# A change to a kernel

A Trainium2 kernel in raw Bass. Each change is traced through the code before it is run; then its result is given, and at the end why.

## The inputs

From the reference program:

~~~python
D_MODEL = 1024
BATCH = 1
SEQ = 512
DEPTH = 1
RWKV_HEADS = 8
RWKV_HEAD = 64
RWKV_W = RWKV_HEADS * RWKV_HEAD
DIFF_HEADS = 4
DIFF_QK = 64
DIFF_V = 2 * DIFF_QK
DIFF_W = DIFF_HEADS * DIFF_V
MIX_W = RWKV_W + DIFF_W
DECAY_LORA = 64
ICLR_LORA = 64
GATE_LORA = 160
RWKV_COLS = [RWKV_W, RWKV_W, RWKV_W, DECAY_LORA, ICLR_LORA, GATE_LORA]
SHIFT_COLS = sum(RWKV_COLS)
DIFF_COLS = [DIFF_HEADS * 2 * DIFF_QK, DIFF_HEADS * 2 * DIFF_QK, DIFF_W]
PROJ_W = SHIFT_COLS + sum(DIFF_COLS)
D_FF = 2816
FFN_RES = 0.5
Q_BLOCK = 128
NORM_EPS = 1e-6
GN_EPS = 64e-5
SUBLN_EPS = 1e-5
_first_inputs = first_inputs
_narrow_inputs = first_inputs
GRID_W = 64
CTX_LEN = 256
D_CONV = 1024
CONV_WIDTH = 31
N_HEADS = 8
QK_NOPE = 128
QK_ROPE = 64
V_DIM = 128
Q_LORA = 384
KV_LORA = 256
ROPE_THETA = 10000.0
ATTN_SCALE = (QK_NOPE + QK_ROPE) ** -0.5
D_FF_2 = ((8 * D_MODEL // 3 + 255) // 256) * 256
EPS = 1e-6
_OFF_Q = 2 * D_CONV
_OFF_KV = _OFF_Q + Q_LORA
_OFF_KR = _OFF_KV + KV_LORA
def setup_inputs(seed=0):
    out = dict(first_inputs(seed))
    for name, value in second_inputs(seed + 1).items():
        if name != "x":
            out[name + "_2"] = value
    for name, value in third_inputs(seed + 2).items():
        if name != "x":
            out[name + "_3"] = value
    return out
def setup_inputs(seed=0):
    import zlib
    import numpy as np
    out = dict(_drawn_inputs(seed))
    spreads = {}
    factors = {'g_q_2': 3.362,
     'g_kv_2': 3.874,
     'ln1_g_3': 2.697,
     'p_3': 5.81,
     'ln1_b_3': 6.504,
     'ple_gate_w_3': 8.0,
     'ple_proj_w_3': 5.798}
    for name, (base, spread) in spreads.items():
        noise = np.random.default_rng([zlib.crc32(name.encode()), seed]).standard_normal(out[name].shape)
        drawn = base * np.exp(spread * noise) if base else spread * noise
        out[name] = __import__('jax').numpy.asarray(drawn.astype(out[name].dtype))
    for name, factor in factors.items():
        out[name] = (out[name] * factor).astype(out[name].dtype)
    return out
~~~

## The kernel

This version passes the check below. Parts that the changes do not touch are left out, as marked.

~~~python
import itertools
from contextlib import ExitStack, contextmanager
import concourse.bass as bass
from concourse import mybir
F32 = mybir.dt.float32
F32R = mybir.dt.float32r
ALU = mybir.AluOpType
ACT = mybir.ActivationFunctionType
AX = mybir.AxisListType
P = 128
SEQ = 512
TT = SEQ // P
CTX = 256
KEYS = CTX + SEQ
D = 1024
DT = D // P
# ... lines 17 to 32 left out
VEC_COLS = [
    ("ffn1_pre_g", 8), ("ffn1_post_g", 8), ("mix_pre_g", 8), ("mix_post_g", 8),
    ("shift_mu", 15), ("w0", 4), ("a0", 4), ("k_k", 4), ("k_a", 4), ("r_k", 4),
    ("gn_w", 4), ("gn_b", 4), ("subln", 1), ("ffn2_pre_g", 8), ("ffn2_post_g", 8), ("lam", 4),
# ... lines 37 to 41 left out
VEC = {}
NVEC = 0
for _name, _n in VEC_COLS:
# ... lines 45 to 51 stand in the diff
class Kit:
    pass
class Pieces:
    def __init__(self, first, rest):
        self.first, self.rest = first, rest
# ... lines 57 to 67 left out
    first = SEM_SETS[_uses[0] % 2]
# ... lines 69 to 77 left out
def macro(nc, first=None, counted=True):
    first = first or MACRO_SETS[_uses[1] % 2]
# ... lines 80 to 83 left out
        def sem(name):
            s = ctx.enter_context(nc.semaphore(f"{name}_{used[0]}", first + used[0]))
            used[0] += 1
            assert first + used[0] <= (MACRO_SETS + SEM_SETS)[1 + (first >= 150)]
            return s
        m.sem = sem
# ... lines 90 to 97 left out
def col(k, name, i=0):
    c = VEC[name] + i
    return k.vecs[:, c:c + 1]
def mat(k, name):
    return k.mats[:, MAT[name], :]
# ... lines 103 to 106 left out
def keep_busy(k, pe, bank, n, cols=slice(0, SEQ)):
    moving = k.mats[:, 0:4, :].rearrange("p m n -> p (m n)")
    for _ in range(n):
        pe.matmul(k.ps[:, bank, cols], mat(k, "ones"), moving[:, cols], start=True, stop=True)
# ... lines 111 to 122 left out
def next_hi(k, act, c):
    act.wait_ge(k.chunk_done, c + 1)
    make_hi(k, act, c + SPLIT)
def next_lo(k, dve, c):
    make_lo(k, dve, c + SPLIT)
# ... lines 128 to 132 left out
def linear(k, n, unroll, entries, evac_act, evac_dve, banks=4, sems=(), pool=None, credits=()):
    g0 = k.chunk
    k.chunk += n
    with stage(k.nc, "acc_free", *sems) as (block, acc_free, *more):
        S = Kit()
        S.acc_free = acc_free
        S.more = more
# ... lines 140 to 181 left out
def dense(k, n_out, kt, h, evac_act, evac_dve, sems=(), banks=4, pool=None, credits=()):
# ... lines 183 to 197 left out
    linear(k, n_out * per, unroll, entries, wrap(evac_act), wrap(evac_dve), banks, sems, pool,
# ... lines 199 to 201 left out
class Background:
    def __init__(self, k, ctx, n, h, banks, evac_act, evac_dve, first=104):
        self.k, self.n, self.h, self.banks = k, n, h, banks
        self.evac_act, self.evac_dve = evac_act, evac_dve
        self.g0, self.at = k.chunk, 0
        k.chunk += n
        self.left, self.passed = (ctx.enter_context(k.nc.semaphore(name, first + i))
                                  for i, name in enumerate(("background_left", "background_passed")))
    def gaps(self, *counts):
        out = []
        for c in counts:
            end = min(8 * self.n, self.at + c)
# ... lines 214 to 224 left out
    def pe(self, pe, gap):
        for s in gap:
            i, t = s // 8, s % 8
            if t == 0:
                pe.wait_ge(self.k.split_ready, self.g0 + i + 1)
                if i >= len(self.banks):
                    pe.wait_ge(self.left, i - len(self.banks) + 1)
# ... lines 232 to 239 left out
    def dve(self, dve, gap):
        for i in self.ended(gap):
            next_lo(self.k, dve, self.g0 + i)
            self.evac_dve(dve, i, self)
# ... lines 244 to 252 left out
    def dve(self, dve, gap):
        pass
# ... lines 255 to 258 left out
def norm(k, src, nt, n, width, eps, gain, dst, shift=None, center=False, scale_x=None):
# ... lines 260 to 262 left out
    with ExitStack() as ctx:
        sq = ctx.enter_context(k.nc.sbuf_tensor(k.name("sq"), [P, 2, n], F32))
# ... lines 265 to 270 left out
        def _(pe):
# ... lines 272 to 275 left out
            for t in range(nt):
                pe.wait_ge(sq_ready, t + 1)
# ... lines 278 to 280 left out
        def _(act):
# ... lines 282 to 284 left out
            for t in range(nt):
                if t >= 2:
                    act.wait_ge(sq_used, t - 1)
                if center:
                    act.wait_ge(centred, t + 1)
                act.activation(sq[:, t % 2, :], src[:, t, :], ACT.Square).then_inc(sq_ready, 1)
            act.wait_ge(sq_used, nt)
            act.activation(rstd[:, 1, :], total, ACT.Ln, bias=k.eps[eps], scale=1.0 / width)               .then_inc(log_ready, 1)
            act.wait_ge(log_ready, 1)
            act.activation(rstd[:, 0, :], rstd[:, 1, :], ACT.Exp, scale=-0.5).then_inc(rstd_ready, 1)
# ... lines 295 to 299 left out
        def _(dve):
            if center:
                dve.wait_ge(mean_ready, 2)
                for t in range(nt):
                    dve.tensor_tensor(src[:, t, :], src[:, t, :], rstd[:, 0, :],
                                      ALU.subtract).then_inc(centred, 1)
            dve.wait_ge(rstd_ready, 1)
# ... lines 307 to 383 left out
        self.k, self.x, self.gain, self.h, self.sq, self.tmp, self.rs = k, x, gain, h, sq, tmp, rs
        self.bank = bank
        self.hi, self.lo, self.sq_ready = m.sem("feed_hi"), m.sem("feed_lo"), m.sem("feed_sq_ready")
# ... lines 387 to 397 left out
        act.activation(self.rs, self.tmp, ACT.Exp, scale=-0.5).then_inc(self.rs_ready, 1)
# ... lines 399 to 430 left out
        self.bank = bank
        self.hi, self.lo, self.sq_ready = m.sem("half_hi"), m.sem("half_lo"), m.sem("half_sq_ready")
# ... lines 433 to 447 left out
        act.activation(self.rs, self.tmp, ACT.Exp, scale=-0.5).then_inc(self.rs_ready, 1)
# ... lines 449 to 474 left out
    def pe_lead(self, pe, g0, outs, between=None):
# ... lines 476 to 501 left out
    def __init__(self, k, m, x, sq, tmp, rs, bank, eps=1e-6):
        self.k, self.x, self.sq, self.tmp, self.rs, self.bank, self.eps = k, x, sq, tmp, rs, bank, eps
        self.sq_ready, self.sq_used = m.sem("factor_sq_ready"), m.sem("factor_sq_used")
# ... lines 505 to 514 left out
        act.activation(self.rs, self.tmp, ACT.Exp, scale=-0.5).then_inc(self.rs_ready, 1)
# ... lines 516 to 540 left out
        self.g0 = k.chunk
        k.chunk += 2 * FFT
        self.gated, self.silu, self.upped = m.sem("gated"), m.sem("silu_ready"), m.sem("upped")
# ... lines 544 to 577 left out
    def dve(self, dve):
        k, rs = self.k, self.feed.rs
        self.feed.dve_ready(dve, self.g0)
        dve.wait_ge(self.feed.rs_ready, 1)
        for i in range(2 * FFT):
            h = i // 2
            if i >= self.feed.chunks:
                next_lo(k, dve, self.g0 + i)
            if i % 2 == 0:
                dve.tensor_tensor(self.sg[:, h % 2, :], k.ps[:, i % 4, :], rs, ALU.mult).then_inc(self.gated, 1)
                if h:
                    self.dve_low(dve, h - 1)
            else:
                dve.tensor_tensor(self.up[:, h % 2, :], k.ps[:, i % 4, :], rs, ALU.mult).then_inc(self.upped, 1)
                dve.wait_ge(self.silu, h + 1)
                dve.wait_ge(self.upped, h + 1)
                dve.tensor_tensor(self.up[:, h % 2, :], self.sg[:, h % 2, :], self.up[:, h % 2, :], ALU.mult)\
                   .then_inc(self.prod, 1)
        self.dve_low(dve, FFT - 1)
# ... lines 597 to 619 left out
    def dve(self, dve, i):
        k, j = self.k, i - 1
        if j < 0 or j >= len(self.tiles):
            return
        f = self.tiles[j]
        if j == 0:
            dve.wait_ge(self.c_ready, 1)
        dve.wait_ge(self.landed[j % 2], 16 * (j // 2 + 1))
        junk = k.ps[:, 6:8, :].rearrange("p a n -> p (a n)")
        if j:
            dve.wait_ge(self.used, self.sums(j))
        if f < 16:
            dve.scalar_tensor_tensor(junk, self.ring[:, j % 2, :], 1.0, self.rows[:, D:2 * D], ALU.mult, ALU.mult,
                                     accum_out=k.mod_c[:, f:f + 1]).then_inc(self.used, 1)
            dve.wait_ge(self.used, self.sums(j) + 1)
        dve.scalar_tensor_tensor(junk, self.ring[:, j % 2, :], 1.0, self.rows[:, 0:D], ALU.mult, ALU.mult,
                                 accum_out=k.mod_x[:, f:f + 1]).then_inc(self.used, 1)
class Normed:
    def __init__(self, k, m, kt, src, gain, x, y, sq, acc, tmp, a, bank, lead=None, src_ready=None,
                 free=(), mod=None):
        self.k, self.kt, self.src, self.gain, self.x, self.y = k, kt, src, gain, x, y
        self.sq, self.acc, self.tmp, self.a, self.bank = sq, acc, tmp, a, bank
        self.lead, self.src_ready, self.free, self.mod = lead, src_ready, free, mod
        self.per = (kt + 7) // 8
        self.g0 = k.chunk
# ... lines 645 to 680 left out
    def act(self, act):
        k = self.k
        last = DT * self.per - 1
# ... lines 684 to 705 left out
        act.activation(self.a, self.tmp, ACT.Exp, scale=-0.5).then_inc(self.a_ready, 1)
# ... lines 707 to 715 left out
    def dve(self, dve):
        for i in range(DT * self.per):
            next_lo(self.k, dve, self.g0 + i)
            if self.mod:
                self.mod.dve(dve, i)
            if i % self.per == 0 and i:
                self.dve_sum(dve, i // self.per - 1)
# ... lines 723 to 862 left out
    def dve(self, dve):
        for i in range(self.cut):
            next_lo(self.k, dve, self.g0 + i)
            self.mod.dve(dve, i)
            if i % self.per == 0 and i:
                self.dve_sum(dve, i // self.per - 1)
        self.dve_sum(dve, self.split - 1)
        for i in range(self.cut, self.n):
            self.mod.dve(dve, i)
# ... lines 872 to 901 left out
        self.g0 = k.chunk
        k.chunk += SHIFTED
        self.left, self.late_ready, self.mixed = m.sem("left_bank"), m.sem("late_ready"), m.sem("mixed")
# ... lines 905 to 936 left out
    def dve(self, dve):
        k, rs = self.k, self.feed.rs
        self.feed.dve_ready(dve, self.g0)
        dve.wait_ge(self.feed.rs_ready, 1)
        for i in range(SHIFTED):
            if i >= self.feed.chunks:
                next_lo(k, dve, self.g0 + i)
            if i >= 2:
                dve.wait_ge(self.mixed, i - 1)
            dve.tensor_tensor(self.pj[:, i % 2, :], k.ps[:, i % 4, :], rs, ALU.mult).then_inc(self.left, 1)
            if i:
                self.dve_mix(dve, i - 1)
        self.dve_mix(dve, SHIFTED - 1)
# ... lines 950 to 998 left out
class DiffAttention:
    JOBS = [(h, i) for h in range(4) for i in range(TT)]
    STEPS = 2 * len(JOBS) + 2
# ... lines 1002 to 1010 left out
    def gaps(self, *counts):
        out = []
        for c in counts:
            end = min(self.STEPS, self.at + c)
# ... lines 1015 to 1052 left out
    def dve(self, dve, gap):
        k, s, st = self.k, self.s, self.st
        for step in gap:
            n = step // 2
            if n >= len(self.JOBS):
                continue
            w = (self.JOBS[n][1] + 1) * P
            if step % 2 == 0:
                e = slice(2 * (n % 2), 2 * (n % 2) + 2)
                dve.wait_ge(self.scores_ready, n + 1)
                dve.tensor_tensor(k.ps[:, 4:6, w - P:w], k.ps[:, 4:6, w - P:w], bcast_mid(mat(k, "after"), 2), ALU.add)\
                   .then_inc(self.masked, 1)
                dve.wait_ge(self.masked, n + 1)
                dve.tensor_reduce(st[:, e, 0:1], k.ps[:, 4:6, 0:w], AX.X, ALU.max).then_inc(self.max_ready, 1)
                dve.wait_ge(self.max_ready, n + 1)
                dve.tensor_scalar(st[:, e, 1:2], st[:, e, 0:1], -0.125, None, ALU.mult).then_inc(self.neg_ready, 1)
            else:
                e = 2 * (n % 2)
                dve.wait_ge(self.exp_ready, 2 * n + 2)
                dve.reciprocal(st[:, e:e + 2, 3:4], st[:, e:e + 2, 2:3]).then_inc(self.rec_ready, 1)
                dve.wait_ge(self.rec_ready, n + 1)
                dve.tensor_tensor(st[:, e + 1, 4:5], st[:, e + 1, 3:4], self.neg_lam, ALU.mult)\
                   .then_inc(self.coef_ready, 1)
                dve.tensor_scalar(s[:, e, 0:w], s[:, e, 0:w], st[:, e, 3:4], None, ALU.mult)\
                   .then_inc(self.p1_ready, 1)
                dve.wait_ge(self.coef_ready, n + 1)
                dve.wait_ge(self.p1_ready, n + 1)
                dve.scalar_tensor_tensor(s[:, e, 0:w], s[:, e + 1, 0:w], st[:, e + 1, 4:5], s[:, e, 0:w],
                                         ALU.mult, ALU.add).then_inc(self.p_ready, 1)
# ... lines 1082 to 1105 left out
def rwkv_prepare(k, rw, v_tok, sig, iclr, kk, sq, th, lora, pc, w65, i65, p65, q65, one65, lora_d, bg):
# ... lines 1107 to 1109 left out
    gaps = bg.gaps(12, 24, 24, 9, 9, 9, 9)
# ... lines 1111 to 1113 left out
    with ExitStack() as ctx:
# ... lines 1115 to 1155 left out
        def _(act):
# ... lines 1157 to 1161 left out
            for n in range(8):
                act.wait_ge(up_done, n + 1)
                act.activation((sig if n < 4 else iclr)[:, n % 4, :], k.ps[:, up_bank(n), :], ACT.Sigmoid,
                               bias=col(k, "w0" if n < 4 else "a0", n % 4)).then_inc(sig_ready, 1)
            for c in range(4):
                act.wait_ge(kk_ready, c + 1)
                act.activation(sq[:, c, :], kk[:, c, :], ACT.Square).then_inc(sq_ready, 1)
            bg.act(act, gaps[1])
            for c in range(4):
                act.wait_ge(clamped, c + 1)
                act.activation(sq[:, c, :], sq[:, c, :], ACT.Ln, scale=float(2 ** 30)).then_inc(log_ready, 1)
            for c in range(4):
                act.wait_ge(log_ready, c + 1)
# ... lines 1175 to 1186 left out
        def _(dve):
            for c in range(4):
                dve.tensor_scalar(kk[:, c, :], key[:, c, :], col(k, "k_k", c), None, ALU.mult).then_inc(kk_ready, 1)
# ... lines 1190 to 1237 left out
class Inverses:
# ... lines 1239 to 1253 left out
    def gp(self, gp, c, l):
        k, split = self.k, self.split
        eye = k.mats[:, MAT["eye"], 0:64]
# ... lines 1257 to 1304 left out
    def dve(self, dve, c, l):
        split = self.split
        for g in range(2):
            x, xt = self.x[g], self.xt(c, g)
            if l == 0:
                dve.wait_ge(self.t_done, self.twelve(c, 0, g))
                dve.tensor_tensor(split(x), split(self.tx[g]), bcast_mid(self.k.mats[:, MAT["eye"], 0:64], self.PAIRS),
                                  ALU.add).then_inc(self.x_added, 1)
                continue
            dve.wait_ge(self.x_done, self.ten(c, l, g))
            if l < self.LEVELS - 1:
                dve.wait_ge(self.x_added, self.added(c, l - 1, g))
                dve.tensor_tensor(x, x, self.tx[g], ALU.add).then_inc(self.x_added, 1)
            if l > 1:
                dve.wait_ge(self.xt_added, self.ten(c, l - 1, g))
            dve.tensor_tensor(xt, xt, self.out[g], ALU.add).then_inc(self.xt_added, 1)
def rwkv_matrices_and_inverses(k, rw, a_t, b_t, v_tok, tri, arb, rv, y, xt, tmp, diff):
# ... lines 1322 to 1324 left out
    last = len(jobs)
    halves = k.mats[:, MAT["halves"], :]
    names = ("mats_ready", "am_ready", "at_ready", "arb_ready", "v_ready", "kept")
    more = ("masked", "t_done", "t_copied", "x_done", "x_added", "xt_added", "xt_begun")
    with stage(k.nc, *names, *more) as (block, mats_ready, am_ready, at_ready, arb_ready, v_ready, kept, *sems):
# ... lines 1330 to 1332 left out
        gaps = diff.gaps(*[1] * 8, *middle * 3, 2, 1, 1, 1, 1, 2)
# ... lines 1334 to 1380 left out
        def _(dve):
            for n, (c, q, T) in enumerate(jobs):
# ... lines 1383 to 1395 left out
                dve.tensor_tensor(arb[:, 2 * c + q, T, :], ps[:, 2 * P + 64:3 * P], halves[:, 64:P],
# ... lines 1397 to 1399 left out
            diff.dve(dve, gaps[last])
            for l in range(1, inv.LEVELS):
                diff.dve(dve, gaps[last + l])
                inv.dve(dve, 3, l)
        @block.scalar
        def _(act):
            for n, (c, q, T) in enumerate(jobs):
                hp, hc = slice(64 * q, 64 * q + 64), slice(c * P + 64 * q, c * P + 64 * q + 64)
# ... lines 1408 to 1413 left out
            for l in range(inv.LEVELS):
                if l:
                    inv.act(act, 3, l)
                diff.act(act, gaps[last + l])
def rwkv_scan_and_finish(k, rw, a_t, pc, v_tok, b_tok, k_tok, xt, arb, rv, y, yd, lam, g_up, g_up_d,
                         s2, r0, u, tmp, sq_d, lg, sq, yg):
    nc = k.nc
    r, gate, bonus, out = rw[:, 3:7, :], rw[:, 7:11, :], rw[:, 11:15, :], rw[:, 3:7, :]
# ... lines 1422 to 1431 stand in the diff
        def rows(j):
            return slice(64 * (j % 2), 64 * (j % 2) + 64)
        def cols(f):
            return slice(256 * f, 256 * f + 256)
        def head(h):
            return h // 2, slice(64 * (h % 2), 64 * (h % 2) + 64), slice(h * 64, h * 64 + 64)
        def beside(pe, j):
            if j:
                pe.wait_ge(bank_left, j)
# ... lines 1441 to 1443 left out
            else:
                c = slice((j - 4) * P, (j - 3) * P)
# ... lines 1446 to 1460 left out
        def _(pe):
            for j in range(8):
# ... lines 1463 to 1505 left out
                mm.then_inc(y_done, 1)
                beside(pe, j)
                if j == 0:
# ... lines 1509 to 1522 stand in the diff
                act.wait_ge(bank_left, c + 1)
                act.activation(sq_d[:, c, :], sq_d[:, c, :], ACT.Ln, bias=k.eps[1e-5], scale=1.0 / P)\
                   .then_inc(diff_log, 1)
# ... lines 1526 to 1528 left out
            for j in range(8):
# ... lines 1530 to 1539 left out
                act.activation(sq_d[:, j, :] if j < 4 else gate[:, j - 4, :], k.ps[:, 7, :], ACT.Copy)\
                   .then_inc(bank_left, 1)
                if j == 1:
                    act.preload_act_table_set("natural_log_exp_and_others")
                if 3 <= j < 7:
                    diff_ln(j - 3)
                if j > 3:
# ... lines 1547 to 1556 stand in the diff
        @block.vector
        def _(dve):
            def add(dst, bank, sem):
                dve.tensor_tensor(dst, dst, k.ps[:, bank, 0:256].rearrange("p (a n) -> p a n", n=64),
# ... lines 1561 to 1568 left out
            def scale_diff(c):
                dve.wait_ge(diff_rs, c + 1)
                dve.scalar_tensor_tensor(yd[:, c, :], yd[:, c, :], lam[:, 6:7], sq_d[:, c, :],
                                         ALU.mult, ALU.mult).then_inc(biased, 1)
            def gated_bias(c):
                dve.wait_ge(bank_left, 5 + c)
                dve.scalar_tensor_tensor(bonus[:, c, :], bonus[:, c, :], col(k, "gn_b", c), gate[:, c, :],
                                         ALU.add, ALU.mult).then_inc(biased, 1)
            dve.memset(s2[:, :, :, :], 0.0).then_inc(zeroed, 1)
            for j in range(8):
                tp, T = rows(j), j // 2
                if j:
                    for f in range(2):
                        dve.wait_ge(as_ready, 2 * j - 1 + f)
                        dve.tensor_tensor(r0[tp, cols(f)], k.ps[tp, AS[f], cols(f)], rv[tp, T, cols(f)], ALU.add)\
                           .then_inc(r0_ready, 1)
# ... lines 1585 to 1590 stand in the diff
                dve.wait_ge(zeroed, 1)
                for q in range(2):
                    hp, o = slice(64 * q, 64 * q + 64), slice(64 * q, 64 * q + 64)
# ... lines 1594 to 1597 left out
                for q in range(2):
                    hp, o = slice(64 * q, 64 * q + 64), slice(64 * q, 64 * q + 64)
                    dve.wait_ge(sum_ready, 2 * j + q + 1)
                    if j:
                        dve.wait_ge(y_done, j)
                    dve.tensor_tensor(s2[hp, (j + 1) % 2, :, o], tmp[hp, :, :],
# ... lines 1604 to 1629 stand in the diff
    q, kk_d, v_d = qkv[:, 0:4, :], qkv[:, 4:8, :], qkv[:, 8:12, :]
    four = lambda name, kb: at(k, name, kb, [P, 4, SEQ])
    v_tok, sig, b_t, a_t, sq = (four(n, kb) for n, kb in (
# ... lines 1633 to 1651 left out
    rwkv_scan_and_finish(k, rw, a_t, pc, v_tok, b_tok, k_tok, xt, arb, rv, y, yd, lam, g_up, g_up_d,
                         at(k, "state", 70, [P, 2, 4, P]), at(k, "r0", 74, [P, 512]), at(k, "u", 76, [P, 512]),
                         at(k, "sum", 78, [P, 4, 64]), four("sq_d", 102), four("lg_y", 54), four("sq_y", 62),
                         four("yg", 86))
# ... lines 1656 to 1660 left out
    sg, up, sq = (at(k, n, kb + o, [P, 2, SEQ]) for n, o in (("sg", 0), ("up", 4), ("sq", 8)))
# ... lines 1662 to 1666 left out
    sg, up, sq, acc, a, rs = block_rings(k, 126)
    first, rest_hi, rest_lo = parts(k, "mid", 62, 8), at(k, "mid_rest_hi", 0, [P, FFT - 8, SEQ], F32R), \
# ... lines 1669 to 1759 left out
    sg, up, sq, acc, a, rs = block_rings(k)
# ... lines 1761 to 1822 left out
def first_block(k, x, vecs, mats, x_t, lora_d, g_up_d):
    nc = k.nc
    with nc.sbuf_tensor("arena_place", [P, 144 * 256], F32):
        rw, qkv, hm = at(k, "rw", 0, [P, 15, SEQ]), at(k, "qkv", 38, [P, 12, SEQ]), parts(k, "hm", 62, DT)
        rs = first_feed_forward(k, x, vecs, mats, x_t, rw, hm)
        def dve_evac(dve, i, bg):
            dve.wait_ge(k.chunk_done, bg.g0 + i + 1)
            dve.tensor_tensor(qkv[:, i, :], bg.bank(i), rs, ALU.mult).then_inc(bg.left, 1)
# ... lines 1831 to 1860 left out
    for i, (m, scale, g) in enumerate(((modx, 8, "g_mix"), (modc, 8, "g_mix"), (modx, 32, "g_ffn"))):
        dve.scalar_tensor_tensor(gains[:, i * DT:(i + 1) * DT], m[:, scale:scale + DT], 1.0,
                                 k.vecs[:, VEC[g]:VEC[g] + DT], ALU.add, ALU.mult).then_inc(made, 1)
class Shift:
# ... lines 1865 to 1870 left out
    def act_hi(self, act, t):
        act.wait_ge(self.val_ready, t + 1)
        act.activation(self.h[0][:, t, :], self.val(t), ACT.Identity, bias=self.shift(t)).then_inc(self.hi, 1)
# ... lines 1874 to 1891 left out
        g0 = k.chunk
# ... lines 1893 to 1995 left out
def latent_heads(k, hx, hc, qa, kv, kr, kr_odd, q_parts, kv_parts, qn, qr, kn, vt, table, sq, rs_q, rs_kv, turned,
# ... lines 1997 to 1999 left out
    bank = lambda o: k.ps[:, ring[o % 6], :]
# ... lines 2001 to 2003 left out
    with macro(k.nc) as m:
# ... lines 2005 to 2010 left out
        g0 = k.chunk
# ... lines 2012 to 2021 left out
        def finished(mm, o):
# ... lines 2023 to 2042 left out
        def _(pe):
            def swap(n):
# ... lines 2045 to 2367 left out
def second_block(k, x, rs, modx, modc, gains, ctx_d, rope_d):
# ... lines 2369 to 2372 left out
    scratch, gates = at(k, "scratch", 22, [P, 2 * KEYS + 6 * SEQ]), at(k, "gates", 40, [P, 16, SEQ])
    with nc.sbuf_tensor("attention_place", [P, 144 * 256], F32):
        sq, val, sg = (at(k, n, kb, [P, 2, SEQ]) for n, kb in (("sq", 140), ("val", 132), ("sg", 128)))
# ... lines 2376 to 2403 left out
    sq, rs_c, tmp = at(k, "conv_sq", 22, [P, 4, SEQ]), at(k, "conv_factor", 30, [P, SEQ]), at(k, "conv_log", 32, [P, SEQ])
# ... lines 2405 to 2413 left out
        g0 = k.chunk
# ... lines 2415 to 2570 left out
    sg, up, sq, acc, a, _ = block_rings(k)
# ... lines 2572 to 2586 left out
        g0 = k.chunk
# ... lines 2588 to 2755 left out
def norm_tiles(k, tiles, gain, scale, eps, ones="ones", bg=Idle(), slices=0, place=None):
    n_tiles = len(tiles)
    assert n_tiles % 4 == 0
    with ExitStack() as ctx:
        sb = lambda n: ctx.enter_context(k.nc.sbuf_tensor(k.name(n), [P, 4, SEQ], F32))
        sq, lg, rs = place or (sb("sq"), sb("lg"), sb("rs"))
        block, sq_ready, sum_ready, log_ready, rs_ready, done = ctx.enter_context(
            stage(k.nc, "sq_ready", "sum_ready", "log_ready", "rs_ready", "done"))
        gaps = bg.gaps(*[slices] * (n_tiles // 4))
# ... lines 2765 to 2808 left out
def branches_front(k, h, qkv, pool_in, mix, k_tok, v_tok, beta, nbeta, g, egc, ekg, egl, mix_d, mix_saved):
# ... lines 2810 to 2812 left out
    pre, sq = at(k, "pre", 117, [P, 4, SEQ + 3]), at(k, "norm_sq", 125.25, [P, 2, SEQ])
# ... lines 2814 to 2821 left out
    pool_chunk, g0 = b0 + 1 + POOL_AT, b0 + 26
# ... lines 2823 to 2827 left out
    both = (slice(0, 64), slice(64, P))
    by_pair = lambda ap: ap.rearrange("p c a -> p (c a)")
    steps = list(itertools.accumulate(w.bit_length() - 1 for w in POOLS))
    with macro(k.nc, 107) as m:
        ba_kept, pre_ready, tap_done, silu_done = (m.sem(n) for n in ("ba_kept", "pre_ready", "tap_done", "silu_done"))
        sq_ready, sum_ready, log_ready, rs_ready, normed = (
            m.sem(n) for n in ("sq_ready", "sum_ready", "log_ready", "rs_ready", "normed"))
# ... lines 2835 to 3029 left out
                dve.tensor_tensor(d[:, i, 0:16], src[:, pad:pad + 16], k.mats[:, MAT["count"], 16 * i:16 * i + 16],
                                  ALU.mult).then_inc(plus, 1)
# ... lines 3032 to 3103 left out
    both = (slice(0, 64), slice(64, P))
# ... lines 3105 to 3119 left out
        gaps = [bg.gaps(1, 1)[:] for n in range(2)] + [bg.gaps(1, 1, 2, 1, 2) for n in range(2, units)]
# ... lines 3121 to 3273 left out
class Centred:
    def __init__(self, k, m, x, sq, mean, rs, eps):
        self.k, self.x, self.sq, self.mean, self.rs, self.eps = k, x, sq, mean, rs, eps
        self.mean_done, self.mean_ready, self.centred = m.sem("mean_done"), m.sem("mean_ready"), m.sem("centred")
        self.sq_ready, self.sq_used = m.sem("ln_sq_ready"), m.sem("ln_sq_used")
        self.logged, self.rs_ready = m.sem("ln_log"), m.sem("ln_rs")
    def pe_mean(self, pe, t, bank):
        mm = pe.matmul(self.k.ps[:, bank, :], mat(self.k, "ones"), self.x[:, t, :], start=t == 0, stop=t == DT - 1)
        if t == DT - 1:
            mm.then_inc(self.mean_done, 1)
    def pe_square(self, pe, r, t, bank):
        pe.wait_ge(self.sq_ready, DT * r + t + 1)
        pe.matmul(self.k.ps[:, bank, :], mat(self.k, "ones"), self.sq[:, t % 2, :], start=t == 0, stop=t == DT - 1)\
          .then_inc(self.sq_used, 1)
    def act_mean(self, act, r, bank):
        act.wait_ge(self.mean_done, r + 1)
        act.activation(self.mean, self.k.ps[:, bank, :], ACT.Copy, scale=1.0 / D).then_inc(self.mean_ready, 1)
    def act_square(self, act, r, t):
        n = DT * r + t
        act.wait_ge(self.centred, n + 1)
        if n >= 2:
            act.wait_ge(self.sq_used, n - 1)
        act.activation(self.sq[:, t % 2, :], self.x[:, t, :], ACT.Square).then_inc(self.sq_ready, 1)
# ... lines 3297 to 3301 left out
        act.activation(self.rs, self.rs, ACT.Exp, scale=-0.5).then_inc(self.rs_ready, 1)
    def dve_centre(self, dve, t):
        dve.tensor_tensor(self.x[:, t, :], self.x[:, t, :], self.mean, ALU.subtract).then_inc(self.centred, 1)
def delta_scan_and_close(k, q, key, k_tok, v_tok, xt, attn, beta, egc, egl, o, gate, h, mix_d, p_d, out, bg, slices):
# ... lines 3306 to 3310 left out
    mixes = at(k, "mix_a", 80, [P, 6, SEQ]), at(k, "mix_b", 96, [P, 2, SEQ])
    mix = [mixes[t // 6][:, t % 6, :] for t in range(DT)]
    half = FF3T // 2
    mid = parts(k, "mid3", 80, half)
    relu, sq = at(k, "relu", 64, [P, 4, SEQ]), at(k, "ln_sq", 72, [P, 2, SEQ])
# ... lines 3316 to 3319 left out
    both = (slice(0, 64), slice(64, P))
# ... lines 3321 to 3324 left out
    o_at = lambda j: o[:, :, 64 * j:64 * j + 64]
    heads = lambda ap: ap.rearrange("p (h n) -> p h n", n=64)
    gaps = bg.gaps(*slices * 8)
    g0 = k.chunk
# ... lines 3329 to 3341 left out
    with macro(k.nc, 150) as m, ExitStack() as ctx:
        (seen_added, seen_sum, shift_ready, front_shifted, back_shifted, all_added, tail_sq, sq_added, tail_mean,
         tail_power, mean_ready, square_ready, var_ready, factor, tail_centred, pe_centred) = (
            ctx.enter_context(k.nc.semaphore("tail_" + n, 107 + i)) for i, n in enumerate(tail))
# ... lines 3346 to 3350 left out
        mix_in, gated, merged, o_hi, o_lo = (m.sem(n) for n in ("mix_in", "gated", "merged", "o_hi", "o_lo"))
# ... lines 3352 to 3366 left out
        def _(sp):
            for j in range(8):
                if j == 6:
                    sp.wait_ge(s_done, 6)
                    sp.dma_start(mixes[0][:, :, :], mix_d[:, 0:6, :]).then_inc(mix_in, 16)
                    sp.wait_ge(r0_ready, 2)
                    sp.dma_start(mixes[1][:, :, :], mix_d[:, 6:8, :]).then_inc(mix_in, 16)
# ... lines 3374 to 3384 left out
            sp.wait_ge(mix_in, 32)
            sp.wait_ge(stored, 16 * DT)
        @m.block.tensor
        def _(pe):
# ... lines 3389 to 3438 left out
                            mm.then_inc(k.chunk_done, 1)
            def chunk(c, hp, bank):
                for t in range(DT):
# ... lines 3442 to 3448 stand in the diff
                if i >= 4:
                    pe.wait_ge(x_out, i - 3)
                chunk(g0 + i, (oh, ol), i % 4)
# ... lines 3452 to 3553 left out
        def _(act):
            def gates(gap):
                bg.act(act, gap)
                if bg.ended(gap):
                    act.preload_act_table_set("natural_log_exp_and_others")
            def head_factor(j):
# ... lines 3560 to 3562 left out
                act.activation(ors[:, :], o_sum, ACT.Ln, bias=k.eps[1e-6], scale=1.0 / P).then_inc(olog, 1)
                act.wait_ge(olog, j + 1)
                act.activation(ors[:, :], ors[:, :], ACT.Exp, scale=-0.5).then_inc(ors_ready, 1)
            act.preload_act_table_set("natural_log_exp_and_others")
            for j in range(8):
                gates(gaps[3 * j])
                if j:
                    head_factor(j - 1)
                gates(gaps[3 * j + 1])
                act.wait_ge(o_done, j + 1)
# ... lines 3573 to 3583 stand in the diff
                    act.wait_ge(p_in, 16)
                    act.activation(ph[:, :, :], p[:, :, :], ACT.Copy).then_inc(p_hi, 1)
            def keep_p(f):
# ... lines 3587 to 3591 left out
            for t in range(DT):
                ln.act_square(act, 0, t)
                if t == 3:
                    next_hi(k, act, gp0)
            ln.act_factor(act, 0, 7)
            for t in range(DT):
# ... lines 3598 to 3600 left out
                if t == 5:
                    next_hi(k, act, gp0 + 1)
            for half_no in range(2):
                c = gm + 2 * half * half_no
                for i in range(half):
                    n = half * half_no + i
                    next_hi(k, act, c + i)
# ... lines 3608 to 3611 left out
                    act.activation(relu[:, n % 4, :], relu[:, n % 4, :], ACT.Square).then_inc(relu_sq, 1)
# ... lines 3613 to 3617 left out
            def tail_square(t):
# ... lines 3619 to 3622 left out
                act.activation(squares[:, t, :], x[:, t, :], ACT.Square).then_inc(tail_sq, 1)
# ... lines 3624 to 3640 left out
            act.activation(square, k.ps[:, 1, :], ACT.Square, scale=1.0 / D).then_inc(square_ready, 1)
            act.wait_ge(var_ready, 1)
            act.activation(rs[:, :], square, ACT.Ln, bias=k.eps[1e-5]).then_inc(factor, 1)
            act.wait_ge(factor, 1)
            act.activation(rs[:, :], rs[:, :], ACT.Exp, scale=-0.5).then_inc(factor, 1)
            for n, t in enumerate(leaving):
                act.wait_ge(last_scaled, n + 1)
                act.activation(x[:, t, :], x[:, t, :], ACT.Identity, bias=col(k, "ln2_b", t)).then_inc(last_ready, 1)
        @m.block.vector
        def _(dve):
            def head_norm(j):
                dve.wait_ge(ors_ready, j + 1)
                dve.wait_ge(o_kept, j + 1)
                dve.scalar_tensor_tensor(o_at(j), o_at(j), col(k, "o_norm"), heads(ors[:, :]), ALU.mult, ALU.mult)\
                   .then_inc(onormed, 1)
            for j in range(8):
# ... lines 3657 to 3670 left out
                bg.dve(dve, gaps[3 * j + 1])
                if j < 7:
                    dve.wait_ge(s_done, j + 1)
# ... lines 3674 to 3697 stand in the diff
                dve.wait_ge(half_out, n + 1)
                dve.scalar_tensor_tensor(x[:, f, :], h[1][:, f, :].bitcast(F32), ALPHA, x[:, f, :], ALU.mult,
                                         ALU.add).then_inc(x_out, 1)
            for i in range(DT):
                next_lo(k, dve, g0 + i)
# ... lines 3703 to 3711 left out
            next_lo(k, dve, gp0)
            dve.wait_ge(ln.rs_ready, 1)
            dve.wait_ge(ln.centred, DT)
            feed.dve_val(dve, 0)
            for t in range(DT):
# ... lines 3717 to 3719 left out
                if t == 5:
                    next_lo(k, dve, gp0 + 1)
# ... lines 3722 to 3795 left out
            def centre(first, end):
                some = x[:, first:end, :]
                dve.tensor_tensor(some, some, bcast_mid(mean[:, :], end - first), ALU.add).then_inc(tail_centred, 1)
# ... lines 3799 to 3807 left out
            for t in leaving:
# ... lines 3809 to 3812 left out
                dve.scalar_tensor_tensor(x[:, t, :], k.ps[:, banks[t], :] if t in banks else x[:, t, :],
                                         col(k, "ln2_g", t), rs[:, :], ALU.mult, ALU.mult).then_inc(last_scaled, 1)
    k.nc.gpsimd.sem_clear(range(107, 107 + len(tail)))
def deltanet(k, qkv, h, pool_in, gate, mix_d, p_d, out):
    nc = k.nc
    q, key, v = by_chunk(qkv, 0), by_chunk(qkv, 1), qkv[:, 16:24, :]
    with ExitStack() as ctx:
# ... lines 3820 to 3823 left out
        def act_evac(act, i, bg):
            if i == 0:
                act.wait_ge(mix_saved, 16)
            if i < 8:
                act.activation(gate[:, i, :], bg.bank(i), ACT.Silu).then_inc(bg.left, 1)
            else:
                act.activation(bg.bank(i), bg.bank(i), ACT.Sigmoid).then_inc(bg.passed, 1)
        def dve_evac(dve, i, bg):
            if i >= 8:
                dve.wait_ge(bg.passed, i - 7)
                dve.tensor_tensor(gate[:, i - 8, :], gate[:, i - 8, :], bg.bank(i), ALU.mult).then_inc(bg.left, 1)
        k_tok, v_tok = at(k, "k_tok", 80, [P, 8, SEQ]), at(k, "v_tok", 96, [P, 8, SEQ])
        branches_front(k, h, qkv, pool_in, gate, k_tok, v_tok, beta, nbeta, g, egc, ekg, egl, mix_d, mix_saved)
        bg = Background(k, ctx, 16, h, (6, 7), act_evac, dve_evac)
# ... lines 3838 to 3851 left out
def bass_three_blocks(nc, wstream, vecs, mats, x_t, lora, g_up, c_rows, wmod, ctx_t, rope_t, p_t, out):
# ... lines 3853 to 3860 left out
    with ExitStack() as ctx:
        sb = lambda n, s, d=F32: ctx.enter_context(nc.sbuf_tensor(n, s, d))
        k.ps = ctx.enter_context(nc.psum_tensor("ps", [P, 8, 512], F32))
# ... lines 3864 to 3867 left out
        k.chunk_done, k.hi_ready, k.split_ready = (
            ctx.enter_context(nc.semaphore(n, 252 + i)) for i, n in enumerate(("chunk_done", "w_hi_ready", "w_split")))
# ... lines 3870 to 3872 left out
        k.eps = {e: k.epsb[:, i:i + 1] for i, e in enumerate((1e-6, 64e-5, 1e-5, 10.397207708399179))}
# ... lines 3874 to 3881 left out
        with stage(nc, "stream_end") as (block, _):
            @block.sync
            def _(sp):
                last = k.chunk
                for s in range(RAW):
                    sp.wait_ge(k.landed[s], 16 * len(range(s, last, RAW)))
# ... lines 3888 to 3918 left out
def _matrices():
    import numpy as np
    i, j = np.arange(P)[:, None], np.arange(P)[None, :]
    same = i // 64 == j // 64
    m = {
# ... lines 3924 to 3930 stand in the diff
    a, b = np.arange(P)[:, None] % 64, np.arange(64)[None, :]
    m["eye"] = np.concatenate([a == b, a > b], 1)
    m["halves"] = np.concatenate([a < b, a <= b], 1)
# ... lines 3934 to 4037 left out
~~~

## The check

Each version is built for the chip and then run in the instruction-level simulator with its race detector on. The run must end, and the outputs must be finite and agree with the reference within bounds. A version can fail by a data race, a semaphore race, a deadlock, NaN or inf, wrong values, a read of memory that it has not written, or a refusal by the build. The simulator fills memory that was never written with NaN and refuses most reads of bytes that still belong to an earlier tile.

## Change 1, to the kernel above

~~~diff
--- before.py
+++ after.py
@@ -45,7 +45,7 @@
     VEC[_name] = NVEC
     NVEC += _n
 MATS = ["ident", "ones", "ones64", "strict", "incl", "strictT", "after",
-        "eye", "fold0", "fold1", "fold2", "swap", "count", "halves"]
+        "eye", "fold0", "fold1", "fold2", "swap", "count", "halves", "centre64"]
 MAT = {n: i for i, n in enumerate(MATS)}
 HALF = SEQ // 2
 HALVES = (slice(0, HALF), slice(HALF, SEQ))
@@ -1422,10 +1422,10 @@
     with macro(nc, first=104, counted=False) as m:
         (zeroed, as_ready, r0_ready, u_done, u_ready, s_done, sum_ready, s_ready, y_done, y_half, y_ready,
          loaded, sig_ready, squared, bank_full, bank_left, diff_log, diff_rs, biased,
-         mean_done, centred, sq_ready, var_done, log_ready, rstd_ready, gated, normed, finished) = (m.sem(n) for n in (
+         centred, sq_ready, var_done, log_ready, rstd_ready, gated, normed, finished) = (m.sem(n) for n in (
              "zeroed", "as_ready", "r0_ready", "u_done", "u_ready", "s_done", "sum_ready", "s_ready", "y_done",
              "y_half", "y_ready", "loaded", "sig_ready", "squared", "bank_full", "bank_left", "diff_log", "diff_rs",
-             "biased", "mean_done", "centred", "sq_ready", "var_done", "log_ready", "rstd_ready", "gated",
+             "biased", "centred", "sq_ready", "var_done", "log_ready", "rstd_ready", "gated",
              "normed", "finished"))
         block = m.block
         AS, U = (0, 5), (1, 6)
@@ -1509,14 +1509,15 @@
                     keep_busy(k, pe, 3, 1)
             pe.wait_ge(y_ready, 8)
             for c in range(4):
-                pe.matmul(k.ps[:, c, :], mat(k, "ones64"), y[:, c, :], start=True, stop=True)\
-                  .then_inc(mean_done, 1)
+                pe.matmul(k.ps[:, c, :], mat(k, "centre64"), y[:, c, :], start=True, stop=True).then_inc(centred, 1)
             for c in range(4):
                 pe.wait_ge(sq_ready, c + 1)
-                pe.matmul(k.ps[:, (4, 5, 6, 0)[c], :], mat(k, "ones64"), sq[:, c, :], start=True, stop=True)\
+                if c == 3:
+                    pe.wait_ge(bank_left, 8)
+                pe.matmul(k.ps[:, 4 + c, :], mat(k, "ones64"), sq[:, c, :], start=True, stop=True)\
                   .then_inc(var_done, 1)
-            pe.wait_ge(bank_left, 8)
-            keep_busy(k, pe, 7, 9)
+            pe.wait_ge(gated, 1)
+            keep_busy(k, pe, 0, 5)
         @block.scalar
         def _(act):
             def diff_ln(c):
@@ -1547,10 +1548,10 @@
                     diff_exp(j - 4)
             for c in range(4):
                 act.wait_ge(centred, c + 1)
-                act.activation(sq[:, c, :], y[:, c, :], ACT.Square).then_inc(sq_ready, 1)
+                act.activation(sq[:, c, :], k.ps[:, c, :], ACT.Square).then_inc(sq_ready, 1)
             for c in range(4):
                 act.wait_ge(var_done, c + 1)
-                act.activation(lg[:, c, :], k.ps[:, (4, 5, 6, 0)[c], :], ACT.Ln, bias=k.eps[64e-5], scale=1.0 / 64)\
+                act.activation(lg[:, c, :], k.ps[:, 4 + c, :], ACT.Ln, bias=k.eps[64e-5], scale=1.0 / 64)\
                    .then_inc(log_ready, 1)
                 act.wait_ge(log_ready, c + 1)
                 act.activation(sq[:, c, :], lg[:, c, :], ACT.Exp, scale=-0.5).then_inc(rstd_ready, 1)
@@ -1585,6 +1586,7 @@
                     add_y(j - 1)
                 if j >= 5:
                     scale_diff(j - 5)
+                    gated_bias(j - 5)
                 if j == 7:
                     break
                 dve.wait_ge(s_done, j + 1)
@@ -1604,26 +1606,18 @@
                                       pc[hp, :, j:j + 1].broadcast_to([64, 4, 64]), ALU.mult)\
                        .then_inc(s_ready, 1)
             add_y(7)
-            gated_bias(0)
+            scale_diff(3)
+            gated_bias(3)
             for c in range(4):
-                dve.wait_ge(mean_done, c + 1)
-                dve.scalar_tensor_tensor(y[:, c, :], k.ps[:, c, :], -1.0 / 64, y[:, c, :], ALU.mult, ALU.add)\
-                   .then_inc(centred, 1)
-            for c in range(4):
-                dve.wait_ge(centred, c + 1)
-                dve.wait_ge(bank_left, 5 + c)
-                dve.scalar_tensor_tensor(yg[:, c, :], y[:, c, :], col(k, "gn_w", c), gate[:, c, :],
+                dve.wait_ge(sq_ready, c + 1)
+                dve.scalar_tensor_tensor(yg[:, c, :], k.ps[:, c, :], col(k, "gn_w", c), gate[:, c, :],
                                          ALU.mult, ALU.mult).then_inc(gated, 1)
-                if c:
-                    gated_bias(c)
             for c in range(4):
                 dve.wait_ge(rstd_ready, c + 1)
                 dve.wait_ge(gated, c + 1)
                 dve.tensor_tensor(yg[:, c, :], yg[:, c, :], sq[:, c, :], ALU.mult).then_inc(normed, 1)
-                if c == 3:
-                    scale_diff(3)
                 dve.wait_ge(normed, c + 1)
-                dve.wait_ge(biased, (4, 5, 6, 7)[c])
+                dve.wait_ge(biased, 8)
                 dve.tensor_tensor(out[:, c, :], yg[:, c, :], bonus[:, c, :], ALU.add).then_inc(finished, 1)
 def mixer(k, rw, qkv, yd, bg, rs, lora_d, g_up_d):
     nc = k.nc
@@ -3442,7 +3436,7 @@
                     mm = products(k, pe, c, k.ps[:, bank, :], hp[0][:, t, :], hp[1][:, t, :], t * P,
                                   t == 0, t == DT - 1)
                 mm.then_inc(k.chunk_done, 1)
-            keep_busy(k, pe, 0, 12)
+            keep_busy(k, pe, 0, 5)
             lead(g0, o_lo, (oh, ol), (0, 1))
             for i in range(2, DT):
                 pe.wait_ge(k.split_ready, g0 + i + 1)
@@ -3573,11 +3567,16 @@
                 act.activation(osq[:, :].rearrange("p (b n) -> p b n", b=2), o_new, ACT.Square).then_inc(osq_ready, 1)
                 act.activation(o_at(j).rearrange("p (b a) n -> p b a n", b=2),
                                o_new.rearrange("p b (a n) -> p b a n", n=64), ACT.Copy).then_inc(o_kept, 1)
-                gates(gaps[3 * j + 2])
+                if j < 7:
+                    gates(gaps[3 * j + 2])
             head_factor(7)
+            next_hi(k, act, bg.g0 + bg.n - 1)
             for t in range(DT):
-                act.wait_ge(merged, t + 1)
+                act.wait_ge(merged, 2 if t < 6 else t - 3)
                 act.activation(oh[:, t, :], o[:, t, :], ACT.Copy).then_inc(o_hi, 1)
+                if t == 6:
+                    bg.evac_act(act, bg.n - 1, bg)
+                    act.preload_act_table_set("natural_log_exp_and_others")
             for i in range(DT):
                 next_hi(k, act, g0 + i)
                 if i == 2:
@@ -3674,24 +3673,39 @@
                     dve.wait_ge(decayed, j + 1)
                     s = s2[:, (j + 1) % 2, :, :]
                     dve.tensor_tensor(s, s, added, ALU.add).then_inc(s_ready, 1)
-                bg.dve(dve, gaps[3 * j + 2])
-            dve.wait_ge(bg.left, bg.n)
+                    bg.dve(dve, gaps[3 * j + 2])
+            def gate_tiles(first, end, c):
+                some = o[:, first:end, c]
+                dve.tensor_tensor(some, some, gate[:, first:end, c], ALU.mult).then_inc(gated, 1)
+            def mix_tiles(first, end, c):
+                some = o[:, first:end, c]
+                dve.tensor_tensor(some, some, mixes[first // 6][:, first % 6:first % 6 + end - first, c], ALU.add)\
+                   .then_inc(merged, 1)
+            front, last = slice(0, 448), slice(448, SEQ)
+            dve.wait_ge(bg.left, bg.n - 1)
             dve.wait_ge(onormed, 7)
-            for t in range(DT):
-                dve.tensor_tensor(o[:, t, 0:448], o[:, t, 0:448], gate[:, t, 0:448], ALU.mult).then_inc(gated, 1)
+            gate_tiles(0, 6, front)
+            gate_tiles(6, 7, front)
+            dve.wait_ge(mix_in, 32)
+            dve.wait_ge(gated, 1)
+            mix_tiles(0, 6, front)
             head_norm(7)
             dve.wait_ge(onormed, 8)
-            dve.tensor_tensor(o_at(7), o_at(7), gate[:, :, 448:512], ALU.mult).then_inc(gated, 1)
-            dve.wait_ge(gated, DT + 1)
-            dve.wait_ge(mix_in, 32)
-            def merge_tile(t):
-                dve.tensor_tensor(o[:, t, :], o[:, t, :], mix[t], ALU.add).then_inc(merged, 1)
-            merge_tile(0)
+            gate_tiles(0, 7, last)
+            dve.wait_ge(gated, 3)
+            mix_tiles(0, 6, last)
+            mix_tiles(6, 7, slice(0, SEQ))
             for t in range(DT):
-                if t + 1 < DT:
-                    merge_tile(t + 1)
                 dve.wait_ge(o_hi, t + 1)
                 dve.tensor_tensor(ol[:, t, :], o[:, t, :], oh[:, t, :].bitcast(F32), ALU.subtract).then_inc(o_lo, 1)
+                if t == 3:
+                    next_lo(k, dve, bg.g0 + bg.n - 1)
+                if t == 6:
+                    bg.evac_dve(dve, bg.n - 1, bg)
+                    dve.wait_ge(bg.left, bg.n)
+                    gate_tiles(7, DT, slice(0, SEQ))
+                    dve.wait_ge(gated, 4)
+                    mix_tiles(7, DT, slice(0, SEQ))
             def residual(n, f, bank):
                 dve.scalar_tensor_tensor(x[:, f, :], h[0][:, f, :].bitcast(F32), ALPHA, k.ps[:, bank, :], ALU.mult,
                                          ALU.add).then_inc(half_out, 1)
@@ -3924,7 +3938,7 @@
         "ident": i == j, "ones": np.ones((P, P)), "ones64": same,
         "strict": same & (i < j), "incl": same & (i <= j), "strictT": same & (i > j),
         "after": np.where(j > i, NEG, 0.0),
-        "swap": (i ^ 16) == j,
+        "swap": (i ^ 16) == j, "centre64": (i == j) - same / 64.0,
         "count": np.ones((P, 1)) * np.concatenate(
             [1.0 / np.minimum(np.arange(1, 17), w) for w in POOLS] + [np.zeros(64)])[None, :],
     }
~~~

### Trace

**Step 1. The hunks.**
1. `MATS` gains "centre64" at the end, so earlier indices stay; the matrix array grows by 128 fp32 columns, 512 bytes per partition.
2. `mean_done` goes; `centred` stays but changes its incrementer.
3. PE: `centre64` products into banks 0 to 3; variances move from banks 4, 5, 6, 0 to 4, 5, 6, 7; filler moves to bank 0.
4. ACT: `Square` and `Ln` read the new banks.
5. DVE: `gated_bias` moves into the loop; yg is made from PSUM; the `biased` wait becomes 8.
6. PE filler before `lead` drops from 12 to 5.
7. ACT of the delta close: gap 23 is skipped; chunk `bg.n - 1` is handled by hand; `merged` waits change.
8. DVE: gating and merging are grouped; tile 7 is finished inside the `ol` loop.
9. `_matrices` defines "centre64".

**Step 2. Is the centring algebra right?** `centre64` is identity minus `same / 64.0`, block-diagonal and symmetric, so the transposed stationary operand is the same matrix. Bank c receives y minus its 64-row mean. Entries 63/64 and -1/64 are exact in fp32. ACT squares bank c, `ones64` sums, and `scale=1.0 / 64` gives the variance. DVE forms bank × gn_w × gate, then multiplies by the inverse deviation in `sq`. The old in-place y is no longer needed by the printed consumers: `out` takes yg and bonus. In numpy, a boolean array minus a float array is legal. The allocation and packing of `mats` are left out; the growth is half a KiB.

**Step 3. Banks 0 to 3.** PE writes them after `pe.wait_ge(y_ready, 8)`, as the removed mean products did. Trip c=0: PE increments `centred` to 1; ACT waits 1, reads bank 0, sets `sq_ready` to 1; DVE waits 1, then reads bank 0. The Trainium skill's PSUM page makes even two readers of one bank and quadrant collide, so ACT against DVE matters. `dve.wait_ge(sq_ready, c + 1)` puts DVE after ACT's completion. At c=3 the same holds for bank 3 with 4. Meanwhile ACT may be in bank c+1 and PE in 4+c: separate banks. The new filler writes bank 0 after `pe.wait_ge(gated, 1)`, which follows DVE's read, itself after ACT's. No overlap remains.

**Step 4. Bank 7.** Could the variance for c=3 hit bank 7 while ACT still copies a gate from it? The copy `k.ps[:, 7, :]` increments `bank_left`, and its eighth value is the j=7 copy. PE waits `bank_left, 8` exactly when c == 3. ACT's `Ln` waits `var_done` 4. Banks 4, 5 and 6 were already variance targets; their scan readers feed y of step 7, so `y_ready` 8 stands behind them. That intermediate chain is partly left out.

**Step 5. sq and yg bytes.** ACT writes sq[c] by Square; PE reads it; the Exp overwrite comes after `var_done` c+1. DVE reads after `rstd_ready` c+1. yg's second tensor is gate: is it written? The wait `bank_left, 5 + c` vanished from the yg loop, but `gated_bias(3)` earlier on the same queue waits `bank_left` 8, covering all four tiles. The instruction has one PSUM tensor input and one SBUF one, which is allowed.

**Step 6. Does the moved gated_bias stall the scan?** At j=5 DVE waits `bank_left` 5, ACT's j=4 copy. Just before, `scale_diff(0)` waits `diff_rs` 1. ACT issues `diff_exp(j - 4)` for j=4 after its j=4 copy, so that older wait already implied this one. The same holds for j=6 and j=7. After the loop `scale_diff(3)` takes the j=7 exponential, and `gated_bias(3)` takes `bank_left` 8. The increments of `biased` are 3+3 in the loop and 2 after: 8, matching `biased, 8`. bonus[c] is modified once and read after that wait.

**Step 7. Which chunk does gap 23 hold?** The values of `slices` are left out. There are 16 × 8 = 128 slices in all; the manual handling presumes that only chunk 15 ends in the last gap. ACT skips it through `if j < 7`, and DVE's `bg.dve` is now inside its `j < 7` block: the two sides match. `dve.wait_ge(bg.left, bg.n - 1)` needs 15, chunks 0 to 14, under the same reading. PE's work in the gap is unchanged; chunk 15 needs `left` 14, supplied by earlier ACT and DVE evacuations.

**Step 8. Chunk 15 by hand.** `act_evac` for i=15 has no chunk wait of its own. `next_hi(k, act, bg.g0 + bg.n - 1)`, earlier on ACT, waits `chunk_done` for that chunk, so PE has finished bank 7. The Sigmoid raises `passed` to 8; `dve_evac` waits 15 - 7 = 8, multiplies, and raises `left` to 16. The order of splitting is kept: the manual `next_hi` precedes those of g0, and the manual `next_lo` at t=3 precedes DVE's. PE's `lead` writes banks 0 and 1, later chunks 0 to 3, never bank 7 before DVE's residual work. The table is restored by the preload after the Sigmoid.

**Step 9. Counts of gated and merged.** Gating increments: tiles 0–5 front 1, tile 6 front 2, tiles 0–6 last 3, tile 7 whole 4. The first merge waits 1, the next pair 3, the final one 4. Merging: tiles 0–5 front 1, their last columns 2, tile 6 whole 3, tile 7 whole 4. ACT's waits are 2 for t=0..5, then 3 and 4. No tile is copied half-merged. `mixes[first // 6]` gives mix_a[0:6], mix_b[0:1] and mix_b[1:2] for starts 0, 6, 7; all are in range and behind `mix_in` 32.

**Step 10. Can the two loops deadlock?** ACT copies t=6 (`o_hi` 7), issues the Sigmoid, then waits `merged` 4. DVE at t=6 waits `o_hi` 7, writes ol[6], waits `passed` 8, gates and merges tile 7, raising `merged` to 4. ACT copies t=7; DVE receives `o_hi` 8. PE may wait on `split_ready` meanwhile, but DVE's t=3 `next_lo` depends on ACT only and on chunk 15, issued by PE before `lead`. The chain is acyclic.

**Step 11. Normalization of tile 7.** `onormed` 7 precedes every front gate, and `head_norm(7)` covers columns 448 to 511 of all eight tiles. `onormed` 8 precedes their use, tile 7 included.

**Step 12. Lifetime of gate and mixes.** Formerly all gating ended before oh was written; now gate[7] and mix_b tile 1 are read after oh[0..6] and ol[0..6]. An overlap of oh or ol with these bytes would break this. The placements of oh, ol and gate are left out, as are any other waits on `gated` or `merged`, whose tops fell from 9 and 8 to 4 and 4. The printed lines show neither fault.

**Step 13. Weighing.** No printed line gives a failure. The riskiest new access is DVE's late evacuation of bank 7, closed by `next_hi`'s `chunk_done` wait and the `passed` wait. In the scan, the shared reads of banks 0 to 3 are closed by `sq_ready`. What remains is unseen placement and the slice split, so the forecast is a pass.

Verdict before the run: it passes the check (chance of passing: 77 in 100).

### Result

The version passed the check. It also gave the right result on a Trainium2 chip.

## Why change 1 passed

A near version failed with a data race:

~~~text
PsumBankConflict: PSUM bank conflict (core 0): DVE READ(ps) and the earlier Activation READ(ps) both use PSUM bank 0, partitions 0-31, and nothing orders them: the earlier instruction is Activation instruction #461 and engine DVE is only synchronized with Activation instructions through #458.
Prior Instruction I-7780 : ACT Activation wait:S[centred_19]>=1 out=[dt.float32@sq_y_59_7289_set:[[2048, 128], [1, 512]]] in=[dt.float32@ps_set:[[4096, 128], [1, 512]], 0, 1, 0] func=ActivationFunctionType.Square  update:S[sq_ready_20]++1
[cut]
~~~

From that version to this one:

~~~diff
--- before.py
+++ after.py
@@ -1607,11 +1607,10 @@
                        .then_inc(s_ready, 1)
             add_y(7)
+            scale_diff(3)
+            gated_bias(3)
             for c in range(4):
-                dve.wait_ge(centred, c + 1)
-                dve.wait_ge(bank_left, 5 + c)
+                dve.wait_ge(sq_ready, c + 1)
                 dve.scalar_tensor_tensor(yg[:, c, :], k.ps[:, c, :], col(k, "gn_w", c), gate[:, c, :],
                                          ALU.mult, ALU.mult).then_inc(gated, 1)
-            scale_diff(3)
-            gated_bias(3)
             for c in range(4):
                 dve.wait_ge(rstd_ready, c + 1)
~~~

The easiest place to break was the pair of readers of PSUM banks 0 to 3. After the change ACT squares `k.ps[:, c, :]` and DVE multiplies the same bank into `yg`. Both are reads, but the Trainium skill's PSUM page states that two engines on one bank and quadrant collide, reads against reads included. The line that keeps it right is `dve.wait_ge(sq_ready, c + 1)`: `sq_ready` is raised by that very Square, so DVE starts on bank c only after ACT has finished with it.

The near version waited on `centred`, which PE raises and which releases ACT and DVE together. Its message names the pair: DVE READ(ps) against the earlier ACT Square, instruction #461, in bank 0, partitions 0-31, with DVE synchronized with ACT only through #458. Its other wait, `bank_left, 5 + c`, covers ACT's gate copies, which precede the Squares, so it orders nothing here.

Moving `scale_diff(3)` and `gated_bias(3)` ahead of the loop keeps the gate tiles covered, since `gated_bias(3)` waits `bank_left` 8. PE's filler writes bank 0 only after `gated` 1, hence after both readers.

The trace in hindsight. The forecast was right. Step 3 decided it: it named the ACT-against-DVE read collision and closed it with `sq_ready`, which the near version's message confirms. Step 5 correctly found the replacement for the dropped `bank_left` wait. The counts hold: `biased` 3+3+2 = 8, `gated` and `merged` 4 each in the delta close, `passed` 15 - 7 = 8.

No printed line shows a false step that bears on the result. Step 13 ranked the late evacuation of bank 7 above these reads; the near run shows the reads were the place that broke.

Step 7 rested on the unseen `slices`, step 4 partly on unseen scan lines, and steps 2 and 12 on unseen placement. The check's pass settles these doubts for the simulator; the chip also gave the right result.

To carry over. When a change makes a second engine read a PSUM bank and quadrant that another engine already reads, check that its wait proves the other read complete, here through a semaphore raised by the other reader, because a producer's semaphore that both readers wait on releases both at once.
